# A change to a kernel

A Trainium2 kernel in raw Bass. Each change is traced through the code before it is run; then its result is given, and at the end why.

## The inputs

From the reference program:

~~~python
D_MODEL = 1024
BATCH = 1
SEQ = 256
DEPTH = 2
DEC_BATCH = 8
DEC_SEQ = 4
PAST_LEN = 2048
PAGE_SIZE = 128
D_MIX = D_MODEL
GROUP_W = D_MIX // 4
H_A = 4
HD_A = GROUP_W // H_A
CONV_W = 4
LRU_C = 8.0
H_B = 4
DK_B = GROUP_W // H_B
DV_B = GROUP_W // H_B
H_C = 4
DK_C = GROUP_W // H_C
DV_C = GROUP_W // H_C
H_D = 4
DK_D = GROUP_W // H_D
DV_D = GROUP_W // H_D
CHUNK = 64
ROPE_BASE = 10000.0
D_FF = 2816
N_EXPERTS = 8
TOP_K = 2
D_FF_EXPERT = 1408
N_DENSE = (DEPTH + 1) // 2
N_MOE = DEPTH // 2
ALPHA = (2.0 * DEPTH) ** 0.25
BETA = (8.0 * DEPTH) ** -0.25
LN_EPS = 1e-5
HEAD_EPS = 1e-6
NEG_BIG = -1e30
LB_FLOOR = 1e-30
PROJ_SIZES = (GROUP_W, GROUP_W,
              H_B * DK_B, H_B * DK_B, H_B * DV_B, H_B * DV_B, H_B, H_B,
              H_C * DK_C, H_C * DK_C, H_C * DV_C, H_C * DV_C,
              H_D * DK_D, H_D * DK_D, H_D * DV_D, H_D * DV_D)
D_IN = sum(PROJ_SIZES)
kernel_name = 'hybrid_rglru_mlstm_retnet_hgrn2_decode_step'
~~~

The reference program's inputs, by name, type and shape:

~~~text
x_prompt: float32 [1, 256, 1024]
x_sample: float32 [8, 4, 1024]
state_rglru_h: float32 [2, 8, 256]
state_rglru_conv: float32 [2, 8, 3, 256]
state_mlstm_C: float32 [2, 8, 4, 64, 64]
state_mlstm_n: float32 [2, 8, 4, 64]
state_mlstm_m: float32 [2, 8, 4]
state_ret_S: float32 [2, 8, 4, 64, 64]
state_hgrn_S: float32 [2, 8, 4, 64, 64]
w_in: float32 [2, 1024, 3592]
w_out: float32 [2, 1024, 1024]
ln_mix_g: float32 [2, 1024]
ln_mix_b: float32 [2, 1024]
ln_ffn_g: float32 [2, 1024]
ln_ffn_b: float32 [2, 1024]
conv_w: float32 [2, 4, 256]
conv_b: float32 [2, 256]
lru_wr: float32 [2, 4, 64, 64]
lru_br: float32 [2, 256]
lru_wi: float32 [2, 4, 64, 64]
lru_bi: float32 [2, 256]
lru_lambda: float32 [2, 256]
mlstm_bi: float32 [2, 4]
mlstm_bf: float32 [2, 4]
mlstm_norm_g: float32 [2, 256]
ret_norm_g: float32 [2, 256]
hgrn_lb: float32 [2, 256]
hgrn_norm_g: float32 [2, 256]
ffn_w1: float32 [1, 1024, 2816]
ffn_w3: float32 [1, 1024, 2816]
ffn_w2: float32 [1, 2816, 1024]
moe_router: float32 [1, 1024, 8]
moe_router_b: float32 [1, 8]
moe_w1: float32 [1, 8, 1024, 1408]
moe_w3: float32 [1, 8, 1024, 1408]
moe_w2: float32 [1, 8, 1408, 1024]
~~~

## The kernel

This version passes the check below. Parts that the changes do not touch are left out, as marked.

~~~python
from contextlib import ExitStack
import numpy as np
import concourse.bass as bass
from concourse import mybir
F32 = mybir.dt.float32
U32 = mybir.dt.uint32
ALU = mybir.AluOpType
ACT = mybir.ActivationFunctionType
AX_X = mybir.AxisListType.X
P = 128
D, KT = 1024, 8
SEQ, NB, DSEQ = 256, 8, 4
NS = NB * DSEQ
T = SEQ + NS
DEPTH, GW, NH, HD = 2, 256, 4, 64
# ... lines 16 to 19 left out
NPT = 28
XA, GA, QB, KB, VB, OB, QC, KC, VC, GC, QD, FD, ID, GD = range(0, NPT, 2)
ALPHA = (2.0 * DEPTH) ** 0.25
LN_EPS, HEAD_EPS = 1e-5, 1e-6
TINY = 2.0 ** -60
WP = 3 + SEQ + NB * (3 + DSEQ)
WC = WP - 3
SC = 3 + SEQ
WS = SEQ + P + NS
LEVELS = (64, 32, 16, 8, 4, 2, 1)
NEG = -1e30
U_IN, U_OUT = (0, 33), (14, 47)
U_UP, U_DOWN, U_MOE = 18, 29, 51
CAP = 96
UP_SLOTS = ((6, 7), (0, 1))
DOWN_SLOTS = ((2, 3, 4), (8, 9, 10))
E_SLOTS = (0, 1, 6, 7, 8, 9, 10, 2, 3, 4, 5)
# ... lines 37 to 44 stand in the diff
for _name, _rows in (("ln_mix_g", 16), ("ln_mix_b", 16), ("ln_ffn_g", 16), ("ln_ffn_b", 16), ("conv_w", 16),
                     ("conv_b", 4), ("lru_br", 4), ("lru_bi", 4), ("lru_lambda", 4), ("mlstm_norm_g", 4),
                     ("ret_norm_g", 4), ("hgrn_norm_g", 4), ("hgrn_lb", 4)):
    VEC[_name] = (sum(r for _, r in VEC.values()), _rows)
NVEC = sum(r for _, r in VEC.values())
SEMAPHORES = """
# ... lines 51 to 64 stand in the diff
    def put(name, a):
        nonlocal at
        a = np.asarray(a, np.float32)
        full = np.zeros((P,) + a.shape[1:], np.float32)
# ... lines 69 to 95 left out
    lg = np.log1p(-(2.0 ** (-5.0 - np.arange(NH))))
# ... lines 97 to 120 left out
def decoder_kernel(nc, A, out, tab, where):
    with ExitStack() as ctx:
        def sb(name, shape):
            return ctx.enter_context(nc.sbuf_tensor(name, shape, F32))
        S = {n: ctx.enter_context(nc.semaphore(n)) for n in SEMAPHORES}
        full = [ctx.enter_context(nc.semaphore(f"slot_full_{i}")) for i in range(17)]
        UP = sb("up_slots", [P, 11, 2048])
        OV = sb("overlay", [P, 11264])
        TB = sb("tables", [P, tab.shape[1]])
        X = sb("x", [P, KT, T])[:, :, :]
# ... lines 131 to 133 left out
        MB = sb("mix_or_moe", [P, 8576])
        WG = sb("gate_weights", [P, KT, 8])
        LW = sb("lru_weights", [P, 2, 2, P])
# ... lines 137 to 139 left out
        SM = sb("small", [P, 640])
        LC = sb("layer_consts", [P, 16])
        RW = sb("router", [P, KT, NE])
        RB = sb("router_bias", [P, NE])
        PS = ctx.enter_context(nc.psum_tensor("ps", [P, 8, 512], F32))
        def tb(name):
            at, rows, shape = where[name]
            n = int(np.prod(shape))
            a = TB[0:rows, at:at + n]
            if len(shape) == 2:
                a = a.rearrange("p (a b) -> p a b", a=shape[0])
            return a
# ... lines 152 to 160 left out
        ident = tb("ident")
        onesc = tb("ones")
        proj = cut(OV, 0, NPT, T)
        mixed = cut(OV, NPT * T, KT, T)
        ROWS = OV[0:NH, (NPT + KT) * T:11264]
# ... lines 166 to 175 left out
        scr = UP[:, 8:11, :].rearrange("p a b -> p (a b)")
        R = [scr[:, 640 * i:640 * i + 640] for i in range(9)]
        VT = cut(MB, 0, 3, 6 * P)
        KTK = cut(MB, 2304, 2, 3, 2 * P)
        S0 = cut(MB, 3840, 3, 2 * NB * HD)
        WT = cut(MB, 6912, NH, WS)
# ... lines 182 to 194 left out
        def slot(s):
            return UP[:, s, :].rearrange("p (k n) -> p k n", k=8)
# ... lines 197 to 206 left out
        QH = sb("sample_queries", [P, 2, 2, NS])
        GE = sb("end_decay", [P, 2, 1 + NB])
        SC0 = sb("chunk_state", [P, 2, HD])
        N0S = sb("tmp_small", [P, 64])
        rli, rlf, rtmp = ROWS[:, 0:T], ROWS[:, T:2 * T], ROWS[:, 2 * T:3 * T]
        risc = ROWS[:, 3 * T:3 * T + NS]
        rb, rm = SM[0:NH, 0:T], SM[0:NH, T:2 * T]
        gsb = SM[0:8, 0:T]
        mcol = SM[:, 2 * T:2 * T + 24].rearrange("p (t k h) -> p t k h", t=3, k=2)
        A2 = {n: R[i][:, 0:2 * WP].rearrange("p (a w) -> p a w", a=2)
              for n, i in (("xc", 1), ("r", 2), ("ig", 3), ("a", 4), ("h", 5), ("om", 6))}
        xpad = R[0][:, 0:2 * WP].rearrange("p (a w) -> p a w", a=2)
        C2 = [R[i][:, 0:2 * T].rearrange("p (a t) -> p a t", a=2) for i in range(9)]
        rotmp = MB[:, 6912:6912 + 4 * T].rearrange("p (a t) -> p a t", a=4)
# ... lines 221 to 226 stand in the diff
        Y = proj[:, QC:QC + 6]
        Y_RET, Y_ML, Y_HG = 0, 2, 4
        SQ6 = proj[:, QB:QB + 6]
        SD6 = proj[:, QD:QD + 6]
        NL = len(LEVELS) + 1
# ... lines 232 to 251 left out
        def _(sp):
# ... lines 253 to 268 left out
            def refill(s, dst, src):
                sp.dma_start(dst, src).then_inc(full[s], 16)
# ... lines 271 to 273 left out
            for l in range(DEPTH):
                if l:
                    sp.wait_ge(S["g_ps"], l)
# ... lines 277 to 347 left out
        def _(pool):
# ... lines 349 to 355 left out
            for l in range(DEPTH):
# ... lines 357 to 382 left out
                def store(dst, src, **kw):
                    pool.dma_start(dst, src, **kw).then_inc(S["states_stored"], 16)
# ... lines 385 to 403 left out
        def _(pe):
            def mm(o, lhsT, rhs, start=True, stop=True):
                return pe.matmul(o, lhsT, rhs, start=start, stop=stop)
            def tr(o, src, k):
                return pe.transpose(o, src, ident[0:k, 0:k])
# ... lines 409 to 412 left out
            tr(PS[:, 1, P:P + 32], nrows[0:32, :], 32).then_inc(S["cols_ps"], 1)
# ... lines 414 to 429 left out
            def tile_out(bank, w, nk, rhs, k0=0, kend=None):
                kend = nk if kend is None else kend
                for k in range(nk):
                    last = mm(PS[:, bank, 0:T], w(k), rhs[:, k0 + k], k0 + k == 0, k0 + k == kend - 1)
# ... lines 434 to 465 stand in the diff
                    for h in range(NH):
                        r, p = rows_of(h)
                        kk, qq = proj[r:r + HD, k + p], proj[r:r + HD, q + p]
# ... lines 469 to 493 left out
                def key(buf, t, h):
                    return KTK[0:(P if t < 2 else NS), buf, t, h * HD:h * HD + HD]
                def sample_states(buf, bank):
                    for h in range(NH):
# ... lines 498 to 506 stand in the diff
                outputs(4, 1, value(1), lambda r, p, b: s0(1)[r:r + HD, p, b, :]).then_inc(S["ry_ps"], 1)
                pe.wait_ge(S["rk_done"], done)
                for h in range(NH):
                    r, p = rows_of(h)
                    o = PS[r:r + HD, 6, p * HD:p * HD + HD]
                    mm(o, key(1, 0, h), value(1)(0, h), True, False)
# ... lines 513 to 544 stand in the diff
                        .to_broadcast([HD, HD])).then_inc(S["my_ps"], 1)
                pe.wait_ge(S["mk_done"], done)
# ... lines 547 to 556 left out
                pe.wait_ge(S["mst_done"], done)
                for e in range(NL):
                    lo = 2 * (e % 2)
# ... lines 560 to 566 stand in the diff
                            last = mm(PS[:, lo + h % 2, (2 * c + p) * P:(2 * c + p) * P + P],
                                      kk[r:r + HD, p, c * P:c * P + P], qq[r:r + HD, p, c * P:c * P + P])
                        if e >= NL - 3:
# ... lines 570 to 572 left out
                pe.wait_ge(S["hk_ready"], done)
# ... lines 574 to 580 left out
                pe.wait_ge(S["hl_done"], NL * done)
# ... lines 582 to 600 left out
                pe.wait_ge(S["sq6_done"], done)
                for i in range(6):
                    last = mm(PS[:, i, 0:T], tb("headmean"), SQ6[:, i])
                last.then_inc(S["var_ps"], 1)
                pe.wait_ge(S["outc_done"], done)
# ... lines 606 to 624 stand in the diff
                    s = 2 + u
                    pe.wait_ge(full[s], 16 * ((LOADS_L1[s] if l else 0) + 1))
                    if u >= 2:
                        pe.wait_ge(S["ev_d"], D_OUT[l] + u - 1)
                    for b in range(2):
                        last = tile_out(2 * (u % 2) + b, lambda k: slot(s)[:, k, b * P:b * P + P], KT, mixed)
                    last.then_inc(S["ps"], 1)
# ... lines 632 to 635 left out
                if l == 0:
                    def up(n, h):
                        for j, s in enumerate(UP_SLOTS[h]):
                            pe.wait_ge(full[s], n * 8 + (16 * ((0, 7)[h] + 1) - 8 * h))
                            for b in range(2):
                                last = tile_out(4 * h + 2 * j + b, lambda k: slot(s)[:, k, b * P:b * P + P], KT, X)
                        last.then_inc(S["ps"], 1)
                    pe.wait_ge(S["ev_d"], D_UP)
                    with pe.Fori(0, 5) as i:
                        for h in range(2):
                            pe.wait_ge(S["ev_d"], i * 2 + (D_UP + h - 1))
                            up(i * 2 + h, h)
                    pe.wait_ge(S["ev_d"], D_UP + 9)
                    up(10, 0)
                    pe.wait_ge(S["ev_d"], D_UP + 11)
                    for m in range(4):
                        if m >= 2:
                            pe.wait_ge(S["ev_d"], D_DOWN + m - 1)
                        for j, s in enumerate(DOWN_SLOTS[m % 2]):
                            before = (1, 0)[m % 2] + m // 2
                            pe.wait_ge(full[s], 16 * (before + 1))
# ... lines 657 to 660 left out
                        last.then_inc(S["ps"], 1)
# ... lines 662 to 667 left out
            last.then_inc(S["logits_ps"], 1)
# ... lines 669 to 672 left out
            last.then_inc(S["xtk_ps"], 1)
# ... lines 674 to 730 left out
            with pe.If(dense):
                pe.wait_ge(S["gbc_done"], 1)
                with pe.Fori(0, NE) as e:
# ... lines 734 to 742 left out
                    for j in range(6):
                        pe.wait_ge(full[11 + j], e * 16 + 16)
                    for m in range(KT):
                        if m >= 2:
                            pe.wait_ge(S["moe_y"], e * KT + (m - 1))
                        tile_out(4 + m % 2, lambda k: W2[:, k, m * P:m * P + P], FT_E, hid_e).then_inc(S["dn_ps"], 1)
                    pe.wait_ge(S["dn_ps"], e * KT + KT)
                    pe.sem_inc(S["w2_used"], 1)
            with pe.Else():
                pe.wait_ge(S["gbc_done"], 1)
                for e in range(NE):
                    mm(PS[:, e, 0:T], ident[0:NE, e:e + 1].to_broadcast([NE, P]), PROW).then_inc(S["pb_ps"], 1)
                pe.wait_ge(S["sg_done"], 1)
# ... lines 756 to 766 left out
            last.then_inc(S["y_ps"], 1)
        @block.scalar
        def _(act):
            def f(o, i, fn, **kw):
                return act.activation(o, i, fn, **kw)
# ... lines 772 to 774 left out
            f(X[:, 4:8, SEQ:T], PS[:, 7, :].rearrange("p (k t) -> p k t", k=4)[:, :, 0:NS], ACT.Copy
              ).then_inc(S["ev_a"], 2)
            act.wait_ge(S["prep_e"], 1)
            f(N0S[:, 0:4], N0S[:, 0:4], ACT.Exp).then_inc(S["prep_exp"], 1)
            act.wait_ge(S["prep_s"], 1)
            f(N0S[:, 40:44], N0S[:, 40:44], ACT.Exp).then_inc(S["prep_exp"], 1)
            def layer_norm(q, l, g, b):
                for h in range(2):
                    act.wait_ge(S["ln_xc"], 2 * q + h + 1)
                    f(SQ[:, 4 * h:4 * h + 4], X[:, 4 * h:4 * h + 4], ACT.Square).then_inc(S["ln_sq"], 1)
                act.wait_ge(S["ln_var_ps"], q + 1)
                f(SDEV, PS[:, 7, 0:T], ACT.Sqrt, bias=LN_EPS).then_inc(S["ln_sd"], 1)
                act.wait_ge(S["ln_xn"], q + 1)
                for k in range(4):
                    last = f(X[:, k], X[:, k], ACT.Identity, scale=vec[g][:, KT * l + k:KT * l + k + 1],
                             bias=vec[b][:, KT * l + k:KT * l + k + 1])
# ... lines 791 to 807 stand in the diff
                        c = 2 * l + p
                        last = f(A2[name][:, p, 0:WC], PS[:, 4 + 2 * ri + p, 0:WC], ACT.Tanh, scale=0.5,
                                 bias=vec[("lru_br", "lru_bi")[ri]][:, c:c + 1])
# ... lines 811 to 855 stand in the diff
                f(SD6, PS[:, 0:6, 0:T], ACT.Sqrt, bias=HEAD_EPS).then_inc(S["sd6_done"], 1)
# ... lines 857 to 869 stand in the diff
                    def up(n, h):
                        act.wait_ge(S["ps"], n + (U_UP + 1))
                        act.wait_ge(S["ev_d"], n + (D_UP - 1))
                        f(sil[:, 2 * h:2 * h + 2], PS[:, 4 * h:4 * h + 2, 0:T], ACT.Silu).then_inc(S["sl"], 1)
# ... lines 874 to 878 left out
            act.wait_ge(S["xtk_ps"], 1)
# ... lines 880 to 884 left out
            last.then_inc(S["xtk_done"], 1)
            act.wait_ge(S["lg_ready"], 1)
            f(PR, LG, ACT.Exp).then_inc(S["pr_exp"], 1)
# ... lines 888 to 897 left out
            def gathered_expert(e, final):
                for ft in range(FT_E):
# ... lines 900 to 902 left out
                    f(sil_g[:, ft % 2], PS[:, ft % 2, 0:CAP], ACT.Silu).then_inc(S["moe_s"], 1)
                if not final:
                    tokens(e + 1)
                for h in range(2):
                    act.wait_ge(S["dn_ps"], e * 2 + (h + 1))
                    f(YTK[:, 512 * h:512 * h + 512], PS[0:CAP, 2 + h, :], ACT.Copy).then_inc(S["yt_done"], 1)
            with act.If(dense):
                with act.Fori(0, NE) as e:
                    for ft in range(FT_E):
# ... lines 912 to 914 left out
                        f(sil_e[:, ft % 2], PS[:, 2 * (ft % 2), 0:T], ACT.Silu).then_inc(S["moe_s"], 1)
# ... lines 916 to 927 left out
        def _(v):
            chain = [0]
            def link(ins):
                chain[0] += 1
                ins.then_inc(S["dve_chain"], 1)
                v.wait_ge(S["dve_chain"], chain[0])
            def sig(ins, s, n):
                ins.then_inc(s, 1)
                v.wait_ge(s, n)
            tt, ts, stt, cp = v.tensor_tensor, v.tensor_scalar, v.scalar_tensor_tensor, v.tensor_copy
            M, AD, SU, MX, MN = ALU.mult, ALU.add, ALU.subtract, ALU.max, ALU.min
# ... lines 939 to 944 left out
            cp(X[:, 0:4, SEQ:T], PS[:, 6, :].rearrange("p (k t) -> p k t", k=4)[:, :, 0:NS]).then_inc(S["ev_d"], 2)
# ... lines 946 to 954 left out
            v.wait_ge(S["prep_exp"], 2)
# ... lines 956 to 974 left out
            link(tt(d2[:, 2:4], d2[:, 0:2], d2[:, 2:4], AD))
            link(tt(d2[:, 2:4], d2[:, 2:4], d2[:, 0:2], SU))
            link(tt(d2[:, 0:2], d2[:, 0:2], d2[:, 0:2], SU))
            ts(LC[:, 4:8], d2, 1e-30, None, MX)
            link(ts(LC[:, 8:12], d2, -1.0, 1.0, M, AD))
            v.memset(SM[:, :], 0.0).then_inc(S["dve_chain"], 1)
            chain[0] += 1
            def layer_norm(q, l, src, g, b):
                v.wait_ge(S["ln_mean_ps"], q + 1)
                for h in range(2):
                    k = slice(4 * h, 4 * h + 4)
                    sig(tt(X[:, k], src[:, k], PS[:, 6, 0:T].unsqueeze(1).to_broadcast([P, 4, T]), SU),
                        S["ln_xc"], 2 * q + h + 1)
                v.wait_ge(S["ln_sd"], q + 1)
                link(v.reciprocal(RSTD, SDEV))
                rb4 = RSTD.unsqueeze(1).to_broadcast([P, 4, T])
                tt(X[:, 0:4], X[:, 0:4], rb4, M).then_inc(S["ln_xn"], 1)
# ... lines 992 to 996 left out
            def mix(l):
                done = l + 1
# ... lines 999 to 1004 stand in the diff
                cp(xs[:, :, :, 3:7], proj[:, XA:XA + 2, SEQ:T].rearrange("p a (b t) -> p a b t", b=NB))
                link(cp(xs[:, :, :, 0:3], STC[:, 48 * l:48 * l + 48].rearrange("p (b c w) -> p w b c", b=NB, c=3)))
                cw, cb, xc = vec["conv_w"], vec["conv_b"], A2["xc"]
                for j in range(4):
                    for p in range(2):
# ... lines 1010 to 1013 left out
                        else:
                            last = stt(xc[:, p, 0:WC], src, cw[:, c:c + 1], xc[:, p, 0:WC], M, AD)
                    if j < 3:
                        link(last)
# ... lines 1018 to 1036 stand in the diff
                tt(rtmp, rlf, tb("negstart"), AD)
                link(tt(N0S[0:NH, 48:56], rlf[:, SEQ:T:DSEQ], M0[:, l, :], AD))
                link(cp(rlf, rli))
# ... lines 1040 to 1047 left out
                tt(risc.rearrange(four, b=NB), rb[:, SEQ:T].rearrange(four, b=NB), m0b, AD)
                ts(rtmp[:, 0:SEQ], rli[:, 0:SEQ], rb[:, SEQ - 1:SEQ], None, AD)
                aend = rb[:, SEQ + DSEQ - 1:T:DSEQ].unsqueeze(2).to_broadcast([NH, NB, DSEQ])
# ... lines 1051 to 1061 stand in the diff
                    last = ts(r[:, p], r[:, p], c, c, M, AD)
                last.then_inc(S["la_ready"], 1)
                link(ts(ig, ig, 0.5, 0.5, M, AD))
                link(tt(ig, ig, xc[:, :, 0:WC], M))
# ... lines 1066 to 1084 stand in the diff
                h0 = STC[:, 96 + 16 * l:112 + 16 * l].rearrange("p (b w) -> p w b", b=NB)
                tmp = N0S[:, 0:16].rearrange("p (w b) -> p w b", w=2)
                link(tt(tmp, a[:, :, starts], h0, M))
# ... lines 1088 to 1094 left out
                v.wait_ge(S["gl_tanh"], done)
                link(ts(C2[7], C2[7], 0.5, 0.5, M, AD))
                link(tt(C2[7], C2[7], ga, M))
                tt(mixed[:, 0:2, 0:SEQ], hh[:, :, 0:SEQ], C2[7][:, :, 0:SEQ], M)
# ... lines 1099 to 1104 stand in the diff
                cp(PFIN[:, 1], PS[:, 6, 0:P].rearrange("p (a v) -> p a v", a=2))
                for p in range(2):
# ... lines 1107 to 1117 stand in the diff
                    ).then_inc(S["mw_done"], 1)
                v.wait_ge(S["mk_ps"], done)
                for t in range(3):
# ... lines 1121 to 1125 left out
                v.wait_ge(S["my_ps"], done)
# ... lines 1127 to 1140 left out
                tt(OUTC[:, 74:90].rearrange("p (b w) -> p w b", b=NB), tmp,
                   PS[:, 6, P + 8:P + 24].rearrange("p (w b) -> p w b", w=2), AD).then_inc(S["outc_done"], 1)
                for p in range(2):
# ... lines 1144 to 1171 stand in the diff
                    bv = b_[:, :, 0:w].rearrange("p a (n s) -> p a n s", s=2 * s)
                    xv = C2[7 + e % 2][:, :, 0:w].rearrange("p a (n s) -> p a n s", s=2 * s)
                    ref = bv[:, :, :, s - 1:s].to_broadcast([P, 2, w // (2 * s), 2 * s])
                    tt(xv, bv, ref, SU).then_inc(S["hx"], 1)
                def merge(e):
                    lo = 2 * (e % 2)
                    v.wait_ge(S["hl_ps"], NL * l + e + 1)
                    if l or e:
                        v.wait_ge(S["hl_done"], NL * l + e)
# ... lines 1181 to 1191 left out
                for e, s in enumerate(LEVELS):
                    if e + 1 < len(LEVELS):
                        boundary(e + 1)
                    v.wait_ge(S["hz"], len(LEVELS) * l + e + 1)
                    lo = 2 * (e % 2)
# ... lines 1197 to 1199 left out
                    v.wait_ge(S["hl_ready"], (NL - 1) * l + e + 1)
# ... lines 1201 to 1206 left out
                last.then_inc(S["hi_ready"], 1)
                merge(NL - 2)
                merge(NL - 1)
                v.wait_ge(S["hi_exp"], done)
                tt(C2[7], C2[7], q_, M)
                tt(C2[8], C2[8], k_, M).then_inc(S["hk_ready"], 1)
                v.wait_ge(S["hk_ps"], done)
                cp(KTK[:, 0, 0:2, :], PS[:, 6, :].rearrange("p (t c) -> p t c", t=2))
                cp(KTK[0:NS, 0, 2, :], PS[0:NS, 7, 0:256]).then_inc(S["hk_done"], 1)
# ... lines 1216 to 1230 left out
                v.wait_ge(S["th_done"], done)
# ... lines 1232 to 1237 left out
                v.wait_ge(S["sd6_done"], done)
                link(v.reciprocal(SD6, SD6))
                for i, g in enumerate(("ret_norm_g", "mlstm_norm_g", "hgrn_norm_g")):
                    for p in range(2):
                        y = Y[:, 2 * i + p]
                        last = stt(y, y, vec[g][:, 2 * l + p:2 * l + p + 1], SD6[:, 2 * i + p], M, M)
                link(last)
                tt(mixed[:, 2:4], Y[:, Y_ML:Y_ML + 2], TH[:, 0:2], M)
# ... lines 1246 to 1258 stand in the diff
                    x2 = X[:, 2 * u:2 * u + 2]
                    stt(x2, x2, ALPHA, PS[:, 2 * (u % 2):2 * (u % 2) + 2, 0:T], M, AD).then_inc(S["ev_d"], 1)
                v.wait_ge(S["ev_d"], D_OUT[l] + 4)
                layer_norm(2 * l, l, X, "ln_mix_g", "ln_mix_b")
                if l == 0:
                    def up(n, t0, h):
                        v.wait_ge(S["sl"], n + 1)
                        tt(hid[:, t0, :], sil[:, 2 * h:2 * h + 2], PS[:, 4 * h + 2:4 * h + 4, 0:T], M).then_inc(S["ev_d"], 1)
# ... lines 1267 to 1272 left out
                    for m in range(4):
                        v.wait_ge(S["ps"], U_DOWN + m + 1)
                        x2 = X[:, 2 * m:2 * m + 2]
                        stt(x2, x2, ALPHA, PS[:, 2 * (m % 2):2 * (m % 2) + 2, 0:T], M, AD).then_inc(S["ev_d"], 1)
                    v.wait_ge(S["ev_d"], D_DOWN + 4)
# ... lines 1278 to 1281 left out
            v.wait_ge(S["logits_ps"], 1)
# ... lines 1283 to 1292 left out
            v.wait_ge(S["pr_exp"], 1)
# ... lines 1294 to 1364 left out
                v.sem_inc(S["moe_sum"], 1)
# ... lines 1366 to 1401 left out
~~~

## The check

Each version is built for the chip and then run in the instruction-level simulator with its race detector on. The run must end, and the outputs must be finite and agree with the reference within bounds. A version can fail by a data race, a semaphore race, a deadlock, NaN or inf, wrong values, a read of memory that it has not written, or a refusal by the build. The simulator fills memory that was never written with NaN and refuses most reads of bytes that still belong to an earlier tile. The race detector takes semaphore waits and drains, with what follows from them, as order. Queue order serves between TensorE's matmuls and transposes, except in the row-tile case below; on another engine it does not order a compute instruction's write after an earlier compute instruction's read, whatever the distance. It also counts as data races, when nothing orders them, two engines on one PSUM bank and 32-partition quadrant, reads included; two matmuls from different row tiles of one tiling mode into one bank and quadrant; and two Pool instructions in which different Q7 cores both read or both write the same 16 partitions, the cores being counted from each operand's start partition. A wait on an engine's compute instruction covers its earlier compute instructions. Most reads of SBUF or PSUM bytes last written under another tensor's name are refused, padding included.

## Change 1, to the kernel above

~~~diff
--- before.py
+++ after.py
@@ -37,8 +37,8 @@
 LOADS_MOE = (19, 19, 4, 4, 4, 2, 6, 6, 2, 2, 2) + (0,) * 6
 LOADS_L1 = (12, 12, 3, 3, 3, 1, 6, 6, 2, 2, 2)
 A_IN = (2, 16)
-D_IN, D_OUT = (2, 35), (16, 49)
-D_UP, D_DOWN = 20, 31
+D_OUT = (2, 21)
+D_UP, D_DOWN = 6, 17
 N_INPUTS = 13 + 3 + 3
 STORES = 3 * 3 + 2 + 6
 VEC = {}
@@ -51,14 +51,14 @@
 tables_in inputs_in g_ps gate_weights_in ps mixed_ready moe_up x_ready_d x_ready_a w2_used y_rows_a
 y_rows_d y_stored small_in lru_zeroed lru_ps lru_in states_stored s0_in vm_r vm_m vm_h v_tok a_done
 rot_done rst_ps hl_ps rst_done mst_done hst_done orow_done cols_ps x_ps ln_mean_ps ln_sq ln_var_ps
-ev_a ev_d v_ps g_sb gif_ps swap_ps xc_ready li_done rs_ps lru_read rk_ps rw_done ry_ps rk_done
-mrow_done mcol_ps ry_done mb_ps ma_ps me_done ms_ps mcol_done mk_ps mw_done mq_done mb_done my_ps
+ev_a me_done v_ps rs_ps rk_ps rw_done ry_ps rk_done ry_done ms_ps mk_ps mw_done mq_done my_ps
 mk_done mst_ps my_done hl_ready hl_done hk_ready hk_ps hk_done hc_ps hc_done hy_ps hst_ps mean_ps
-sq6_done var_ps outc_done centered orow_ps logits_ps xtk_ps gates_done gt_ps slots_done xtk_done
+sq6_done var_ps outc_done centered orow_ps ev_d g_sb gif_ps xc_ready li_done mrow_done lru_read
+mcol_ps mb_ps mb_done mcol_done swap_ps ma_ps logits_ps xtk_ps gates_done gt_ps slots_done xtk_done
 pt_ps flag_ready gbc_ps sel_ready ga_ps xe_done moe_h dn_ps yt_done sc_ev sc_ps gbc_done moe_y pb_ps
-sg_done moe_sum y_ps prep_e prep_exp prep_s ln_xc ln_sd ln_xn mz act_chain m_ln gl_sq gl_in gl_tanh
-la_ready a_exp om_ready a_sqrt m_rows hf_ready hf_exp hg_ready hq_tanh hg_ln hx hz hi_ready hi_exp
-th_done sd6_done sl lg_ready pr_exp moe_s dve_chain ye_ready moe_g
+sg_done moe_sum y_ps prep_e prep_exp prep_s ln_xc ln_sd ln_xn gl_sq mz act_chain m_ln gl_in gl_tanh
+m_rows la_ready a_exp om_ready a_sqrt hf_ready hf_exp hg_ready hq_tanh hg_ln th_done hx hz hi_ready
+hi_exp sd6_done sl lg_ready pr_exp moe_s dve_chain ye_ready moe_g
 """.split()
 def shape_tables():
     parts, where, at = [], {}, 0
@@ -221,6 +221,7 @@
         Vm = scr[0:NS, 0:4 * NB * HD].rearrange("p (h b v) -> p h b v", h=NH, b=NB)
         E = scr[:, 3840:3840 + NH * WS].rearrange("p (h w) -> p h w", h=NH)
         embc = R[4][:, 0:640].rearrange("p (a w) -> p a w", a=2)
+        k_hg, q_hg, lg_hg, b_hg = proj[:, FD:FD + 2], mixed[:, 6:8], proj[:, GA:GA + 2], proj[:, XA:XA + 2]
         TH = scr[:, 2560:2560 + 6 * T].rearrange("p (a t) -> p a t", a=6)
         AT = WT.rearrange("p h w -> p (h w)")[:, 0:1024].rearrange("p (c h i) -> p c h i", c=2, h=NH)
         ATs = WT.rearrange("p h w -> p (h w)")[0:NS, 1024:1024 + NH * NS].rearrange("p (h i) -> p h i", h=NH)
@@ -434,32 +435,14 @@
                 return last
             def mix(l):
                 done = l + 1
-                pe.wait_ge(S["gate_weights_in"], 16 * done)
-                for k in range(KT):
-                    last = mm(PS[0:8, 6, 0:T], WG[:, k, :], X[:, k], k == 0, k == KT - 1)
-                last.then_inc(S["g_ps"], 1)
                 pe.wait_ge(S["ev_a"], A_IN[l] + 14)
-                pe.wait_ge(S["ev_d"], D_IN[l] + 14)
+                pe.wait_ge(S["me_done"], done)
                 for t in range(3):
                     n = P if t < 2 else NS
                     for i, tile in enumerate((VB, VB + 1, VC, VC + 1, ID, ID + 1)):
                         last = tr(PS[0:n, 2 * t + i // 3, (i % 3) * P:(i % 3) * P + P],
                                   proj[:, tile, t * P:t * P + n], P)
                 last.then_inc(S["v_ps"], 1)
-                pe.wait_ge(S["g_sb"], done)
-                mm(PS[0:NH, 7, 0:T], ident[0:8, 0:NH], gsb)
-                mm(PS[0:NH, 6, 0:T], ident[0:8, NH:8], gsb).then_inc(S["gif_ps"], 1)
-                pe.wait_ge(S["v_tok"], done)
-                for i in range(4):
-                    last = mm(PS[:, i, 0:T], tb("swap"), proj[:, QC + i])
-                last.then_inc(S["swap_ps"], 1)
-                pe.wait_ge(S["xc_ready"], done)
-                pe.wait_ge(S["lru_in"], 64 * done)
-                pe.wait_ge(S["li_done"], done)
-                for ri in range(2):
-                    for p in range(2):
-                        last = mm(PS[:, 4 + 2 * ri + p, 0:WC], LW[:, ri, p, :], A2["xc"][:, p, 0:WC])
-                last.then_inc(S["lru_ps"], 1)
                 def rows_of(h):
                     return HD * (h % 2), h // 2
                 def scores(q, k, ready):
@@ -498,9 +481,8 @@
                         r, p = rows_of(h)
                         last = mm(PS[r:r + HD, bank + p, :], key(buf, 2, h), Vm[:, h].rearrange("p b v -> p (b v)"))
                     return last
-                pe.wait_ge(S["rot_done"], done)
+                pe.wait_ge(S["v_tok"], done)
                 scores(QC, KC, S["rs_ps"])
-                pe.wait_ge(S["lru_read"], done)
                 keys(lambda p: proj[:, KC + p], S["rk_ps"])
                 pe.wait_ge(S["rw_done"], done)
                 pe.wait_ge(S["s0_in"], 96 * done)
@@ -513,32 +495,13 @@
                     mm(o, key(1, 1, h), value(1)(1, h), False, True)
                 pe.wait_ge(S["vm_r"], done)
                 sample_states(1, 0).then_inc(S["rst_ps"], 1)
-                pe.wait_ge(S["mrow_done"], done)
-                for t in range(3):
-                    n = P if t < 2 else NS
-                    for k, row in enumerate((rli, rtmp)):
-                        last = tr(PS[0:n, 7, t * 8 + k * 4:t * 8 + k * 4 + 4], row[:, t * P:t * P + n], NH)
-                last.then_inc(S["mcol_ps"], 1)
                 pe.wait_ge(S["ry_done"], done)
-                for p in range(2):
-                    mm(PS[:, 4 + p, 0:T], tb("selpair")[:, p], rlf)
-                    last = mm(PS[:, 4 + p, T:T + NS], tb("selpair")[:, p], risc)
-                last.then_inc(S["mb_ps"], 1)
                 pe.wait_ge(S["rst_done"], done)
-                for h in range(NH):
-                    sel = ident[0:NH, h:h + 1].to_broadcast([NH, P])
-                    mm(PS[:, h, 0:WS], ident, tb("causal"), True, False)
-                    mm(PS[:, h, 0:SEQ], sel, rb[:, 0:SEQ], False, False)
-                    mm(PS[:, h, SEQ:SEQ + P], sel, rb[:, P:SEQ], False, False)
-                    last = mm(PS[:, h, SEQ + P:WS], sel, rb[:, SEQ:T], False, True)
-                last.then_inc(S["ma_ps"], 1)
-                pe.wait_ge(S["me_done"], done)
                 scores(QB, KB, S["ms_ps"])
-                pe.wait_ge(S["mcol_done"], done)
+                pe.wait_ge(S["rk_done"], done)
                 keys(lambda p: proj[:, KB + p], S["mk_ps"])
                 pe.wait_ge(S["mw_done"], done)
                 pe.wait_ge(S["mq_done"], done)
-                pe.wait_ge(S["mb_done"], done)
                 outputs(4, 0, value(0), lambda r, p, b: s0(0)[r:r + HD, p, b, :])
                 outputs(0, 0, lambda t, h: onesc[0:(P if t < 2 else NS), 0:HD],
                         lambda r, p, b: STC[r:r + HD, 128 + 16 * l + 2 * b + p:129 + 16 * l + 2 * b + p]
@@ -560,7 +523,7 @@
                     pe.wait_ge(S["hl_ready"], (NL - 1) * l + min(e + 1, NL - 1))
                     if e >= 2:
                         pe.wait_ge(S["hl_done"], NL * l + e - 1)
-                    qq, kk = (C2[lo], C2[lo + 1]) if e < NL - 1 else (C2[5], C2[4])
+                    qq, kk = (C2[lo], C2[lo + 1]) if e < NL - 1 else (q_hg, k_hg)
                     for h in range(NH):
                         r, p = rows_of(h)
                         for c in range(2):
@@ -606,19 +569,69 @@
                 pe.wait_ge(S["centered"], done)
                 tr(PS[0:90, 6, 0:P], OUTC[:, 0:90], P).then_inc(S["orow_ps"], 1)
             for l in range(DEPTH):
+                done = l + 1
                 pe.wait_ge(S["ev_a"], A_IN[l])
-                pe.wait_ge(S["ev_d"], D_IN[l])
+                pe.wait_ge(S["ev_d"], D_OUT[l])
                 if l:
                     pe.wait_ge(S["x_ready_a"], 2 * l)
                     pe.wait_ge(S["x_ready_d"], 2 * l)
-                with pe.Fori(0, 7) as i:
+                def panel(i, h):
+                    pe.wait_ge(full[h], i * 16 + 16 * ((LOADS_L1[h] if l else 0) + 1))
+                    pe.wait_ge(S["ev_a"], i * 2 + (A_IN[l] + h - 1))
+                    for b in range(2):
+                        last = tile_out(2 * h + b, lambda k: slot(h)[:, k, b * P:b * P + P], KT, X)
+                    last.then_inc(S["ps"], 1)
+                pe.wait_ge(S["gate_weights_in"], 16 * done)
+                for k in range(KT):
+                    last = mm(PS[0:8, 6, 0:T], WG[:, k, :], X[:, k], k == 0, k == KT - 1)
+                last.then_inc(S["g_ps"], 1)
+                panel(0, 0)
+                panel(0, 1)
+                pe.wait_ge(S["g_sb"], done)
+                mm(PS[0:NH, 7, 0:T], ident[0:8, 0:NH], gsb)
+                mm(PS[0:NH, 6, 0:T], ident[0:8, NH:8], gsb).then_inc(S["gif_ps"], 1)
+                panel(1, 0)
+                panel(1, 1)
+                pe.wait_ge(S["xc_ready"], done)
+                pe.wait_ge(S["lru_in"], 64 * done)
+                pe.wait_ge(S["li_done"], done)
+                for ri in range(2):
+                    for p in range(2):
+                        last = mm(PS[:, 4 + 2 * ri + p, 0:WC], LW[:, ri, p, :], A2["xc"][:, p, 0:WC])
+                last.then_inc(S["lru_ps"], 1)
+                with pe.Fori(2, 4) as i:
                     for h in range(2):
-                        pe.wait_ge(full[h], i * 16 + 16 * ((LOADS_L1[h] if l else 0) + 1))
-                        pe.wait_ge(S["ev_a"], i * 2 + (A_IN[l] + h - 1))
-                        pe.wait_ge(S["ev_d"], i * 2 + (D_IN[l] + h - 1))
-                        for b in range(2):
-                            last = tile_out(2 * h + b, lambda k: slot(h)[:, k, b * P:b * P + P], KT, X)
-                        last.then_inc(S["ps"], 1)
+                        panel(i, h)
+                pe.wait_ge(S["mrow_done"], done)
+                pe.wait_ge(S["lru_read"], done)
+                for t in range(3):
+                    n = P if t < 2 else NS
+                    for k, row in enumerate((rli, rtmp)):
+                        last = tr(PS[0:n, 7, t * 8 + k * 4:t * 8 + k * 4 + 4], row[:, t * P:t * P + n], NH)
+                last.then_inc(S["mcol_ps"], 1)
+                for p in range(2):
+                    mm(PS[:, 4 + p, 0:T], tb("selpair")[:, p], rlf)
+                    last = mm(PS[:, 4 + p, T:T + NS], tb("selpair")[:, p], risc)
+                last.then_inc(S["mb_ps"], 1)
+                panel(4, 0)
+                panel(4, 1)
+                pe.wait_ge(S["mb_done"], done)
+                pe.wait_ge(S["mcol_done"], done)
+                for i in range(4):
+                    last = mm(PS[:, 4 + i, 0:T], tb("swap"), proj[:, QC + i])
+                last.then_inc(S["swap_ps"], 1)
+                panel(5, 0)
+                panel(5, 1)
+                pe.wait_ge(S["rot_done"], done)
+                for h in range(NH):
+                    sel = ident[0:NH, h:h + 1].to_broadcast([NH, P])
+                    mm(PS[:, 4 + h, 0:WS], ident, tb("causal"), True, False)
+                    mm(PS[:, 4 + h, 0:SEQ], sel, rb[:, 0:SEQ], False, False)
+                    mm(PS[:, 4 + h, SEQ:SEQ + P], sel, rb[:, P:SEQ], False, False)
+                    last = mm(PS[:, 4 + h, SEQ + P:WS], sel, rb[:, SEQ:T], False, True)
+                last.then_inc(S["ma_ps"], 1)
+                panel(6, 0)
+                panel(6, 1)
                 mix(l)
                 pe.wait_ge(S["mixed_ready"], l + 1)
                 for u in range(4):
@@ -791,17 +804,20 @@
                 last.then_inc(S["x_ready_a"], 1)
             def mix(l):
                 done = l + 1
-                act.wait_ge(S["v_ps"], done)
-                for t in range(3):
-                    n = P if t < 2 else NS
-                    for i in range(2):
-                        last = f(VT[0:n, t, 384 * i:384 * i + 384], PS[0:n, 2 * t + i, 0:384], ACT.Copy)
-                last.then_inc(S["v_tok"], 1)
+                def panel(i, h):
+                    act.wait_ge(S["ps"], i * 2 + (U_IN[l] + h + 1))
+                    f(proj[:, bass.ds(i * 4 + 2 * h, 2), :], PS[:, 2 * h:2 * h + 2, 0:T], ACT.Copy
+                      ).then_inc(S["ev_a"], 1)
+                panel(0, 0)
+                panel(0, 1)
+                act.wait_ge(S["ev_a"], A_IN[l] + 2)
+                f(C2[7], proj[:, GA:GA + 2], ACT.Square).then_inc(S["gl_sq"], 1)
+                panel(1, 0)
                 act.wait_ge(S["mz"], done)
                 f(rtmp, rtmp, ACT.Exp, scale=-1.0).then_inc(S["act_chain"], 1)
                 act.wait_ge(S["act_chain"], done)
                 f(rtmp, rtmp, ACT.Ln, bias=1.0).then_inc(S["m_ln"], 1)
-                f(C2[7], proj[:, GA:GA + 2], ACT.Square).then_inc(S["gl_sq"], 1)
+                panel(1, 1)
                 act.wait_ge(S["lru_ps"], done)
                 for ri, name in enumerate(("r", "ig")):
                     for p in range(2):
@@ -811,45 +827,62 @@
                 last.then_inc(S["lru_read"], 1)
                 act.wait_ge(S["gl_in"], done)
                 f(C2[7], C2[7], ACT.Tanh).then_inc(S["gl_tanh"], 1)
-                act.wait_ge(S["la_ready"], done)
-                f(A2["a"][:, :, 0:WC], A2["r"][:, :, 0:WC], ACT.Exp)
-                f(A2["h"][:, :, 0:WC], A2["r"][:, :, 0:WC], ACT.Tanh).then_inc(S["a_exp"], 1)
-                act.wait_ge(S["om_ready"], done)
-                f(A2["om"][:, :, 0:WC], A2["om"][:, :, 0:WC], ACT.Sqrt, scale=-1.0).then_inc(S["a_sqrt"], 1)
+                panel(2, 0)
                 act.wait_ge(S["m_rows"], done)
                 f(rlf, rm, ACT.Exp, scale=-1.0)
                 f(risc, risc, ACT.Exp)
                 f(rtmp, rtmp, ACT.Exp).then_inc(S["mrow_done"], 1)
+                act.wait_ge(S["la_ready"], done)
+                f(A2["a"][:, :, 0:WC], A2["r"][:, :, 0:WC], ACT.Exp)
+                f(A2["h"][:, :, 0:WC], A2["r"][:, :, 0:WC], ACT.Tanh).then_inc(S["a_exp"], 1)
+                panel(2, 1)
+                act.wait_ge(S["om_ready"], done)
+                f(A2["om"][:, :, 0:WC], A2["om"][:, :, 0:WC], ACT.Sqrt, scale=-1.0).then_inc(S["a_sqrt"], 1)
+                panel(3, 0)
+                panel(3, 1)
                 act.wait_ge(S["mb_ps"], done)
                 act.wait_ge(S["a_done"], done)
                 f(embc, PS[:, 4:6, 0:T + NS], ACT.Copy).then_inc(S["mb_done"], 1)
+                panel(4, 0)
+                panel(4, 1)
+                panel(5, 0)
+                panel(5, 1)
+                act.wait_ge(S["hf_ready"], done)
+                f(k_hg, k_hg, ACT.Exp).then_inc(S["hf_exp"], 1)
                 act.wait_ge(S["ma_ps"], done)
                 act.wait_ge(S["mcol_done"], done)
                 for h in range(NH):
-                    f(E[:, h, 0:SEQ], PS[:, h, 0:SEQ], ACT.Exp, bias=mcol[:, 0, 0, h:h + 1])
-                    f(E[:, h, SEQ:SEQ + P], PS[:, h, SEQ:SEQ + P], ACT.Exp, bias=mcol[:, 1, 0, h:h + 1])
-                    last = f(E[0:NS, h, SEQ + P:WS], PS[0:NS, h, SEQ + P:WS], ACT.Exp, bias=mcol[0:NS, 2, 0, h:h + 1])
+                    f(E[:, h, 0:SEQ], PS[:, 4 + h, 0:SEQ], ACT.Exp, bias=mcol[:, 0, 0, h:h + 1])
+                    f(E[:, h, SEQ:SEQ + P], PS[:, 4 + h, SEQ:SEQ + P], ACT.Exp, bias=mcol[:, 1, 0, h:h + 1])
+                    last = f(E[0:NS, h, SEQ + P:WS], PS[0:NS, 4 + h, SEQ + P:WS], ACT.Exp,
+                             bias=mcol[0:NS, 2, 0, h:h + 1])
                 last.then_inc(S["me_done"], 1)
-                act.wait_ge(S["hf_ready"], done)
-                f(C2[4], C2[4], ACT.Exp).then_inc(S["hf_exp"], 1)
+                panel(6, 0)
                 act.wait_ge(S["hg_ready"], done)
-                f(C2[5], proj[:, QD:QD + 2], ACT.Tanh, scale=0.5).then_inc(S["hq_tanh"], 1)
-                f(C2[7], C2[7], ACT.Ln)
-                f(C2[8], C2[8], ACT.Ln).then_inc(S["hg_ln"], 1)
+                f(q_hg, proj[:, QD:QD + 2], ACT.Tanh, scale=0.5).then_inc(S["hq_tanh"], 1)
+                f(lg_hg, lg_hg, ACT.Ln)
+                f(b_hg, b_hg, ACT.Ln).then_inc(S["hg_ln"], 1)
+                panel(6, 1)
+                act.wait_ge(S["v_ps"], done)
+                for t in range(3):
+                    n = P if t < 2 else NS
+                    for i in range(2):
+                        last = f(VT[0:n, t, 384 * i:384 * i + 384], PS[0:n, 2 * t + i, 0:384], ACT.Copy)
+                last.then_inc(S["v_tok"], 1)
+                act.wait_ge(S["mst_done"], done)
+                for i, tile in enumerate((OB, GC, GD)):
+                    last = f(TH[:, 2 * i:2 * i + 2], proj[:, tile:tile + 2], ACT.Tanh, scale=0.5)
+                last.then_inc(S["th_done"], 1)
                 for e, s in enumerate(LEVELS):
                     act.wait_ge(S["hx"], len(LEVELS) * l + e + 1)
                     left, right = level_view(C2[7 + e % 2], s)
                     f(right, right, ACT.Exp)
                     f(left, left, ACT.Exp, scale=-1.0).then_inc(S["hz"], 1)
                 act.wait_ge(S["hi_ready"], done)
-                f(C2[7], C2[6], ACT.Exp)
+                f(C2[7], b_hg, ACT.Exp)
                 f(C2[8], C2[8], ACT.Exp)
-                f(GE[:, :, 0:1], C2[6][:, :, SEQ - 1:SEQ], ACT.Exp)
-                f(GE[:, :, 1:1 + NB], C2[6][:, :, SEQ + DSEQ - 1:T:DSEQ], ACT.Exp).then_inc(S["hi_exp"], 1)
-                act.wait_ge(S["hk_ready"], done)
-                for i, tile in enumerate((OB, GC, GD)):
-                    last = f(TH[:, 2 * i:2 * i + 2], proj[:, tile:tile + 2], ACT.Tanh, scale=0.5)
-                last.then_inc(S["th_done"], 1)
+                f(GE[:, :, 0:1], b_hg[:, :, SEQ - 1:SEQ], ACT.Exp)
+                f(GE[:, :, 1:1 + NB], b_hg[:, :, SEQ + DSEQ - 1:T:DSEQ], ACT.Exp).then_inc(S["hi_exp"], 1)
                 act.wait_ge(S["centered"], done)
                 f(SQ6, Y, ACT.Square).then_inc(S["sq6_done"], 1)
                 act.wait_ge(S["var_ps"], done)
@@ -857,13 +890,6 @@
                 act.wait_ge(S["orow_ps"], done)
                 f(OROW[0:90, :], PS[0:90, 6, 0:P], ACT.Copy).then_inc(S["orow_done"], 1)
             for l in range(DEPTH):
-                with act.Fori(0, 7) as i:
-                    for h in range(2):
-                        act.wait_ge(S["ps"], i * 2 + (U_IN[l] + h + 1))
-                        f(proj[:, bass.ds(i * 4 + 2 * h, 1), :], PS[:, 2 * h:2 * h + 1, 0:T], ACT.Copy
-                          ).then_inc(S["ev_a"], 1)
-                act.wait_ge(S["ev_a"], A_IN[l] + 14)
-                act.wait_ge(S["ev_d"], D_IN[l] + 14)
                 mix(l)
                 layer_norm(2 * l, l, "ln_mix_g", "ln_mix_b")
                 if l == 0:
@@ -999,6 +1025,9 @@
                 if l:
                     v.wait_ge(S["orow_ps"], l)
                     v.wait_ge(S["states_stored"], 16 * STORES * l)
+                v.wait_ge(S["g_ps"], done)
+                cp(gsb, PS[0:8, 6, 0:T]).then_inc(S["g_sb"], 1)
+                v.wait_ge(S["ev_a"], A_IN[l] + 1)
                 xs = xpad[:, :, SC:WP].rearrange("p a (b s) -> p a b s", b=NB)
                 v.memset(xpad[:, :, 0:3], 0.0)
                 cp(xpad[:, :, 3:SC], proj[:, XA:XA + 2, 0:SEQ])
@@ -1018,19 +1047,16 @@
                 last.then_inc(S["xc_ready"], 1)
                 cp(OUTC[:, 0:6].rearrange("p (c w) -> p w c", c=3), xpad[:, :, SEQ:SEQ + 3])
                 cp(OUTC[:, 6:54].rearrange("p (b c w) -> p w b c", b=NB, c=3), xs[:, :, :, 4:7])
-                v.wait_ge(S["g_ps"], done)
-                cp(gsb, PS[0:8, 6, 0:T]).then_inc(S["g_sb"], 1)
                 v.wait_ge(S["gif_ps"], done)
                 v.wait_ge(S["small_in"], 80)
                 ts(rli, PS[0:NH, 7, 0:T], GB[:, 0, l:l + 1], None, AD)
                 sig(ts(rlf, PS[0:NH, 6, 0:T], GB[:, 1, l:l + 1], None, AD), S["li_done"], done)
                 stt(rtmp, rlf, -1.0, rlf, M, MX).then_inc(S["mz"], 1)
-                v.wait_ge(S["swap_ps"], done)
-                qk = proj[:, QC:QC + 4]
-                tt(rotmp, PS[:, 0:4, 0:T], tb("sin").unsqueeze(1).to_broadcast([P, 4, T]), M)
-                link(tt(qk, qk, tb("cos").unsqueeze(1).to_broadcast([P, 4, T]), M))
-                sig(tt(qk, qk, rotmp, AD), S["rot_done"], done)
-                link(tt(QH[:, 1], qk[:, 0:2, SEQ:T], tb("retinter"), M))
+                ga = proj[:, GA:GA + 2]
+                v.wait_ge(S["gl_sq"], done)
+                c0 = 0.7978845608028654
+                link(ts(C2[7], C2[7], 0.044715 * c0, c0, M, AD))
+                tt(C2[7], C2[7], ga, M).then_inc(S["gl_in"], 1)
                 v.wait_ge(S["m_ln"], done)
                 link(stt(rlf, rlf, 0.0, rtmp, MN, SU))
                 v.tensor_tensor_scan(rb, tb("keep256"), rlf, 0.0, M, AD)
@@ -1051,11 +1077,6 @@
                 tt(rtmp[:, SEQ:T].rearrange(four, b=NB), rli[:, SEQ:T].rearrange(four, b=NB), aend, AD
                    ).then_inc(S["m_rows"], 1)
                 r, ig, a, hh, om = (A2[n][:, :, 0:WC] for n in ("r", "ig", "a", "h", "om"))
-                ga = proj[:, GA:GA + 2]
-                v.wait_ge(S["gl_sq"], done)
-                c0 = 0.7978845608028654
-                link(ts(C2[7], C2[7], 0.044715 * c0, c0, M, AD))
-                tt(C2[7], C2[7], ga, M).then_inc(S["gl_in"], 1)
                 v.wait_ge(S["lru_read"], done)
                 for p in range(2):
                     c = LC[:, 2 * l + p:2 * l + p + 1]
@@ -1066,19 +1087,6 @@
                 v.wait_ge(S["a_exp"], done)
                 link(tt(om, a, a, M))
                 stt(om, om, 1.0, hh, AD, M).then_inc(S["om_ready"], 1)
-                v.wait_ge(S["rs_ps"], done)
-                rd = tb("retdecay")
-                tt(WT[:, :, 0:SEQ + P], PS[:, 0:4, 0:SEQ + P], rd[:, :, 0:SEQ + P], M)
-                tt(WT[0:NS, :, SEQ + P:WS], PS[0:NS, 0:4, SEQ + P:WS], rd[0:NS, :, SEQ + P:WS], M
-                   ).then_inc(S["rw_done"], 1)
-                v.wait_ge(S["rk_ps"], done)
-                kw = tb("retkeyw")
-                for t in range(3):
-                    n = P if t < 2 else NS
-                    last = tt(KTK[0:n, 1, t, :].rearrange("p (h d) -> p h d", h=NH),
-                              PS[0:n, 6 + t // 2, (t % 2) * 256:(t % 2) * 256 + 256].rearrange("p (h d) -> p h d", h=NH),
-                              kw[0:n, t].unsqueeze(2).to_broadcast([n, NH, HD]), M)
-                last.then_inc(S["rk_done"], 1)
                 v.wait_ge(S["a_sqrt"], done)
                 link(tt(ig, ig, om, M))
                 starts = slice(SC, WC, 3 + DSEQ)
@@ -1099,6 +1107,51 @@
                 tt(mixed[:, 0:2, SEQ:T].rearrange("p a (b t) -> p a b t", b=NB),
                    A2["h"][:, :, SC:WP].rearrange("p a (b s) -> p a b s", b=NB)[:, :, :, 0:DSEQ],
                    C2[7][:, :, SEQ:T].rearrange("p a (b t) -> p a b t", b=NB), M).then_inc(S["a_done"], 1)
+                v.wait_ge(S["mcol_ps"], done)
+                cp(mcol[:, 0:2], PS[:, 7, 0:16].rearrange("p (t k h) -> p t k h", t=2, k=2))
+                sig(cp(mcol[0:NS, 2], PS[0:NS, 7, 16:24].rearrange("p (k h) -> p k h", k=2)), S["mcol_done"], done)
+                v.wait_ge(S["mb_done"], done)
+                tt(QH[:, 0], proj[:, QB:QB + 2, SEQ:T], embc[:, :, T:T + NS], M).then_inc(S["mq_done"], 1)
+                v.wait_ge(S["swap_ps"], done)
+                qk = proj[:, QC:QC + 4]
+                tt(rotmp, PS[:, 4:8, 0:T], tb("sin").unsqueeze(1).to_broadcast([P, 4, T]), M)
+                link(tt(qk, qk, tb("cos").unsqueeze(1).to_broadcast([P, 4, T]), M))
+                sig(tt(qk, qk, rotmp, AD), S["rot_done"], done)
+                link(tt(QH[:, 1], qk[:, 0:2, SEQ:T], tb("retinter"), M))
+                k_, q_, b_, lg = k_hg, q_hg, b_hg, lg_hg
+                v.wait_ge(S["ev_a"], A_IN[l] + 12)
+                ts(k_, k_, -1.0, 80.0, M, MN).then_inc(S["hf_ready"], 1)
+                v.wait_ge(S["hf_exp"], done)
+                link(ts(b_, k_, 1.0, None, AD))
+                link(v.reciprocal(b_, b_))
+                for p in range(2):
+                    c = 2 * l + p
+                    link(stt(k_[:, p], k_[:, p], LC[:, 8 + c:9 + c], b_[:, p], M, M))
+                    last = ts(b_[:, p], b_[:, p], LC[:, 8 + c:9 + c], LC[:, 4 + c:5 + c], M, AD)
+                link(last)
+                ts(lg, b_, TINY, None, MX)
+                ts(b_, b_, TINY, 1.0 / TINY, MN, M).then_inc(S["hg_ready"], 1)
+                v.wait_ge(S["hq_tanh"], done)
+                link(ts(q_, q_, 0.5, 0.5, M, AD))
+                link(tt(q_, q_, proj[:, QD:QD + 2], M))
+                v.wait_ge(S["hg_ln"], done)
+                link(tt(lg, lg, b_, AD))
+                for p in range(2):
+                    last = v.tensor_tensor_scan(b_[:, p], tb("keep128"), lg[:, p], 0.0, M, AD)
+                link(last)
+                v.wait_ge(S["rs_ps"], done)
+                rd = tb("retdecay")
+                tt(WT[:, :, 0:SEQ + P], PS[:, 0:4, 0:SEQ + P], rd[:, :, 0:SEQ + P], M)
+                tt(WT[0:NS, :, SEQ + P:WS], PS[0:NS, 0:4, SEQ + P:WS], rd[0:NS, :, SEQ + P:WS], M
+                   ).then_inc(S["rw_done"], 1)
+                v.wait_ge(S["rk_ps"], done)
+                kw = tb("retkeyw")
+                for t in range(3):
+                    n = P if t < 2 else NS
+                    last = tt(KTK[0:n, 1, t, :].rearrange("p (h d) -> p h d", h=NH),
+                              PS[0:n, 6 + t // 2, (t % 2) * 256:(t % 2) * 256 + 256].rearrange("p (h d) -> p h d", h=NH),
+                              kw[0:n, t].unsqueeze(2).to_broadcast([n, NH, HD]), M)
+                last.then_inc(S["rk_done"], 1)
                 v.wait_ge(S["ry_ps"], done)
                 cp(Y[:, Y_RET:Y_RET + 2], PS[:, 4:6, 0:T]).then_inc(S["ry_done"], 1)
                 v.wait_ge(S["rst_ps"], done)
@@ -1107,11 +1160,6 @@
                     st = S0[:, 1, 512 * p:512 * p + 512]
                     last = stt(st, st, tb("retstate")[:, p:p + 1], PS[:, p, :], M, AD)
                 last.then_inc(S["rst_done"], 1)
-                v.wait_ge(S["mcol_ps"], done)
-                cp(mcol[:, 0:2], PS[:, 7, 0:16].rearrange("p (t k h) -> p t k h", t=2, k=2))
-                sig(cp(mcol[0:NS, 2], PS[0:NS, 7, 16:24].rearrange("p (k h) -> p k h", k=2)), S["mcol_done"], done)
-                v.wait_ge(S["mb_done"], done)
-                tt(QH[:, 0], proj[:, QB:QB + 2, SEQ:T], embc[:, :, T:T + NS], M).then_inc(S["mq_done"], 1)
                 v.wait_ge(S["ms_ps"], done)
                 stt(WT[:, :, 0:SEQ + P], PS[:, 0:4, 0:SEQ + P], HD ** -0.5, E[:, :, 0:SEQ + P], M, M)
                 stt(WT[0:NS, :, SEQ + P:WS], PS[0:NS, 0:4, SEQ + P:WS], HD ** -0.5, E[0:NS, :, SEQ + P:WS], M, M
@@ -1144,28 +1192,8 @@
                     st = S0[:, 0, 512 * p:512 * p + 512]
                     last = tt(st, st, PS[:, 2 + p, :], AD)
                 last.then_inc(S["mst_done"], 1)
-                k_, q_, b_ = C2[4], C2[5], C2[6]
-                ts(k_, proj[:, FD:FD + 2], -1.0, 80.0, M, MN).then_inc(S["hf_ready"], 1)
-                v.memset(scr[:, 0:2560], 0.0)
+                v.memset(scr[:, 0:2304], 0.0)
                 link(v.memset(MB[:, 6912:8576], 0.0))
-                v.wait_ge(S["hf_exp"], done)
-                link(ts(q_, k_, 1.0, None, AD))
-                link(v.reciprocal(q_, q_))
-                for p in range(2):
-                    c = 2 * l + p
-                    link(stt(k_[:, p], k_[:, p], LC[:, 8 + c:9 + c], q_[:, p], M, M))
-                    last = ts(q_[:, p], q_[:, p], LC[:, 8 + c:9 + c], LC[:, 4 + c:5 + c], M, AD)
-                link(last)
-                ts(C2[7], q_, TINY, None, MX)
-                ts(C2[8], q_, TINY, 1.0 / TINY, MN, M).then_inc(S["hg_ready"], 1)
-                v.wait_ge(S["hq_tanh"], done)
-                link(ts(q_, q_, 0.5, 0.5, M, AD))
-                link(tt(q_, q_, proj[:, QD:QD + 2], M))
-                v.wait_ge(S["hg_ln"], done)
-                link(tt(C2[7], C2[7], C2[8], AD))
-                for p in range(2):
-                    last = v.tensor_tensor_scan(b_[:, p], tb("keep128"), C2[7][:, p], 0.0, M, AD)
-                link(last)
                 def boundary(e):
                     s = LEVELS[e]
                     w = SEQ if s >= DSEQ else T
@@ -1246,13 +1274,6 @@
                 tt(mixed[:, 4:6], Y[:, Y_RET:Y_RET + 2], TH[:, 2:4], M)
                 tt(mixed[:, 6:8], Y[:, Y_HG:Y_HG + 2], TH[:, 4:6], M).then_inc(S["mixed_ready"], 1)
             for l in range(DEPTH):
-                with v.Fori(0, 7) as i:
-                    for h in range(2):
-                        v.wait_ge(S["ps"], i * 2 + (U_IN[l] + h + 1))
-                        cp(proj[:, bass.ds(i * 4 + (2 * h + 1), 1), :], PS[:, 2 * h + 1:2 * h + 2, 0:T]
-                           ).then_inc(S["ev_d"], 1)
-                v.wait_ge(S["ev_d"], D_IN[l] + 14)
-                v.wait_ge(S["ev_a"], A_IN[l] + 14)
                 mix(l)
                 for u in range(4):
                     v.wait_ge(S["ps"], U_OUT[l] + u + 1)
~~~

### Trace

1. Hunks in order.
 - Constants: `D_IN` goes; `D_OUT = (2, 21)`, `D_UP, D_DOWN = 6, 17`.
 - Semaphore list: reordered.
 - Aliases: `k_hg` = proj 22:24, `q_hg` = mixed 6:8, `lg_hg` = proj 2:4, `b_hg` = proj 0:2.
 - PE `mix`: gate, swap, LRU, mcol, mb and ma blocks leave; `rk_done` and `v_tok` waits are placed; the diagonal level reads `q_hg, k_hg`.
 - PE layer loop: `panel(i, h)` in banks 2h, 2h+1, with the moved blocks in banks 4 to 7.
 - ACT `mix`: two-tile panels, all counted on `ev_a`; E from banks 4 to 7; TH after `mst_done`. ACT's Fori goes.
 - DVE: gate copy first; gelu and the HGRN preparation move earlier, the rotation later; memset of scr shrinks to 2304; the Fori goes.

2. Counts. `ev_d` starts at 2. Layer 0 adds 4 (6 = `D_UP`), 11 up steps (17 = `D_DOWN`), then 4 (21 = `D_OUT[1]`). `ev_a` starts at 2 and gains 14 panels, giving 16 = `A_IN[1]`. These agree. All semaphore names used in the printed code are still in the list.

3. Panels. `panel(i, h)` writes banks last drained by panel (i-1, h), whose increment brings `ev_a` to A_IN+2(i-1)+h+1 = A_IN+2i+h-1, exactly the value waited. Panel (0,0) waits A_IN-1 and writes proj 0:2. Panel (3,1) waits A_IN+6 and fills proj 14:16. Panel (6,1) waits A_IN+12 and fills 26:28. `Fori(2, 4)` covers i = 2 and 3. The ACT copy of two tiles matches two banks.

4. Could banks 4 to 7 collide?
 - The gate uses bank 6; `g_sb` precedes gif in 7 and 6.
 - `li_done` precedes the LRU matmuls in 4 to 7; `lru_read` precedes mcol in 7 and mb in 4 and 5.
 - `mb_done` and `mcol_done` precede swap; `rot_done` precedes ma; `me_done` precedes the v transposes into banks 0 to 5.
 
 At layer 1, `x_ready_a` and `x_ready_d` cover the layer-norm reads of banks 6 and 7. In `mix`, `rk_done` precedes the second `keys`, and `rst_done` precedes the second scores. No pair of engines is left open there.

5. Is there a cycle of waits?
 - PE stops at `xc_ready` and `li_done`; DVE reaches both after `ev_a` A_IN+1 and `gif_ps`, which are issued earlier.
 - ACT takes (1,0), then `mz`, then (1,1), then `lru_ps`. PE needs only A_IN+1 and A_IN+2 for those panels.
 - PE `mrow_done` needs `m_rows` and ACT past (2,0); ACT then reaches (3,1), which PE has issued.
 - PE `rot_done` needs `mb_done` and `swap_ps`, both available.
 - DVE's A_IN+12 is panel (5,1), and `hf_exp` follows it on ACT before `ma_ps`.
 - ACT's `hg_ready` comes from DVE before DVE waits for `rs_ps`.
 
 No cycle appears in the printed lines. The SP and Pool waits are left out.

6. Do the moved swap reads see data? They read proj 12:16. Panel (4,1) has already waited for A_IN+8, which is panel (3,1). ACT's read of proj QD for `q_hg` follows `hg_ready`, behind DVE's wait for A_IN+12. Both reads are ordered after their writes.

7. Does TH run over live bytes? TH is scr 2560:4288; embc is 2560:3200; E is 3840:5504. Their DVE readers precede `mst_done`, which ACT waits for. C2[7] and C2[8] start at 4480 and 5120. The move closes on `mst_done`.

8. The memset now ends at 2304, while C2[3] is scr 1920:2496. Columns 2304:2496 keep old `ig` values, offsets 384 to 576 of R[3], all within the second half's 315:627 that was written. Those are finite. A block-level score needs a mask between blocks in any case, but the merge lines that apply it are left out, so no failure is claimed.

9. Gate copy at layer 0. `v.memset(SM[:, :], 0.0).then_inc(S["dve_chain"], 1)` has no wait, and `cp(gsb, ...)` overwrites SM[0:8, 0:288] after waiting only on `g_ps`. PE's gate block waits on `ev_a`, `ev_d` and `gate_weights_in`, none of which covers the memset. Previously a `link` came between. This is write after write on DVE with only queue order. The check states the rule for write after read, so this one stays possible.

10. The HGRN preparation in new storage. `b_` is proj 0:2, last read by the convolution; the `sig` on `rot_done` covers that. `lg` is proj 2:4, whose ACT read closed on `gl_sq`, and DVE's own reads are covered too. Then:
 `link(last)`
 `ts(lg, b_, TINY, None, MX)`
 `ts(b_, b_, TINY, 1.0 / TINY, MN, M).then_inc(S["hg_ready"], 1)`
 The first `ts` reads all 576 elements of `b_`, and the second writes those same 576 in place. Is there a wait between? The first is bare: no `link`, no `sig`, no drain. `link(last)` lies before both, and the increment on `hg_ready` lies after both. The removed code read `q_` and wrote C2[7] and C2[8], so its pair had no write onto a shared source. The new aliases make the destination of the second equal to the source of the first.

11. Does anything else order that pair? Both are DVE instructions, so only the queue stands between them. The Trainium skill's VectorE page describes a pipeline flush after each operation and warns that this flush is not a data-visibility fence. The check says that on engines other than TensorE queue order does not order a write after an earlier read, whatever the distance. Elsewhere this kernel waits before such a write: `link(tt(N0S[0:NH, 48:56], rlf...` precedes `link(cp(rlf, rli))`. The pair is therefore a reported race on proj 0:2, or likely one, in layer 0 already.

12. Neighbours of that pair. In the loop over p, `link(stt(k_[:, p], ..., b_[:, p]))` is waited before `ts(b_[:, p], ...)` writes, so those close. The scan writes `b_` after `link(tt(lg, lg, b_, AD))`, which closes too. `hg_ln` precedes the reads of ACT's two logarithms. `q_hg` is overwritten by the final `mixed[:, 6:8]` only after the level work, behind `hk_ps`.

13. Weighing. The write of `b_` after the unwaited read by `ts(lg, b_, ...)` exists on every schedule and falls under the stated rule. The SM memset followed by `cp(gsb, ...)` comes earlier and, if reported, is of the same class. Counts, banks and waits hold in the printed lines. The forecast is a data race on SBUF from the vector queue.

Verdict before the run: it fails with a data race (chance of passing: 6 in 100).

### Result

The version failed with a data race.

~~~text
RaceCondition: Single-core race (core 0)
WRITE(small) without proper synchronization with prior op WRITE(small) which is DVE instruction #47, but this WRITE is only synchronized with DVE instructions through #46.
Prior Instruction I-4198 : DVE Memset wait:S[dve_chain]>=37 out=[dt.float32@small_set:[[640, 128], [1, 640]]] mode=Const constant=0  update:S[dve_chain]++1
Current Instruction I-4200 : DVE TensorCopy wait:S[g_ps]>=1 out=[dt.float32@small_set:[[640, 8], [1, 288]]] in=[dt.float32@ps_set+3072:[[4096, 8], [1, 288]]]  update:S[g_sb]++1
~~~

## Trying a fix

Step 9 found this pair: I-4198 is `v.memset(SM[:, :], 0.0)`, DVE #47, and I-4200 is `cp(gsb, ...)`, synchronized only through #46. A wait on the memset is missing. Steps 10 and 11 found the same slip on `b_`, mended too.

~~~diff
--- before.py
+++ after.py
@@ -1004,6 +1004,5 @@
             ts(LC[:, 4:8], d2, 1e-30, None, MX)
             link(ts(LC[:, 8:12], d2, -1.0, 1.0, M, AD))
-            v.memset(SM[:, :], 0.0).then_inc(S["dve_chain"], 1)
-            chain[0] += 1
+            link(v.memset(SM[:, :], 0.0))
             def layer_norm(q, l, src, g, b):
                 v.wait_ge(S["ln_mean_ps"], q + 1)
@@ -1130,5 +1129,5 @@
                     last = ts(b_[:, p], b_[:, p], LC[:, 8 + c:9 + c], LC[:, 4 + c:5 + c], M, AD)
                 link(last)
-                ts(lg, b_, TINY, None, MX)
+                link(ts(lg, b_, TINY, None, MX))
                 ts(b_, b_, TINY, 1.0 / TINY, MN, M).then_inc(S["hg_ready"], 1)
                 v.wait_ge(S["hq_tanh"], done)
~~~

`link` keeps the memset's single increment and adds the wait, so chain counts hold and `cp(gsb, ...)` is ordered. The second `link` closes the read of `b_` before its overwrite; its count comes from the same Python counter, and the wait needs only DVE's own instruction. What remains is a second hidden fault: the memset shortened to 2304, or left-out SP, Pool and merge lines. No printed line shows one, so passing is more likely than not. Chance of passing: 77 in 100.

The patched version passed the check.

The run confirms the patch in the simulator; it was not run on a chip. The first `link` cures the reported fault. The second orders the write of `b_` after the read by `ts(lg, b_, ...)`, which the check's rule asks for. The two pairs differ in kind: `b_` is a write after a read, not a write after a write, and no message named it.

## Why change 1 failed

The deciding rule comes from the message: a write after an earlier write of the same bytes on the DVE queue needs a wait or an explicit drain. Before the change the convolution's `link` calls stood between the two writes, and their `dve_chain` counts included the memset. A memset that landed late would zero gate values. No run here tested whether it can on a chip.

The trace in hindsight. The forecast of a data race was right, but it led with a pair that the message does not name. Step 9 found the reported pair, then ranked it low: "The check states the rule for write after read, so this one stays possible". That reading was too narrow: the check lets queue order serve between TensorE's matmuls and transposes, the row-tile case apart, and not between two DVE writes of the same bytes. Step 11 says "The pair is therefore a reported race on proj 0:2". By the check's rule that pair lacks order, but the message names the earlier write after write on `small`, and no printed run reports proj 0:2. Step 13 makes that pair the ground of the forecast. The patched version adds a wait there, so its pass does not show that the pair was at fault. It does settle the doubts about panel counts, banks, waits and the shorter memset in the simulator. Steps 5 and 8 rested partly on left-out lines.

To carry over. When a vector write is moved to the start of a phase, look back for earlier writes and reads of the same bytes, setup memsets included, that no wait covers before the moved write; in this check, write after write on that queue needs order as write after read does.
